# A change to a kernel

A Trainium2 kernel in raw Bass. Each change is traced through the code before it is run; then its result is given, and at the end why.

## The inputs

From the reference program:

~~~python
D_MODEL = 1024
BATCH = 1
SEQ = 512
DEPTH = 2
DEC_BATCH = 8
DEC_SEQ = 1
PAST_LEN = 4096
PAGE_SIZE = 128
D_MIX = 2 * D_MODEL
CONV_WIDTH = 4
CHUNK = 64
NORM_EPS = 1e-6
SSD_WIDTH = D_MIX // 2
SSD_HEAD_DIM = 64
SSD_HEADS = SSD_WIDTH // SSD_HEAD_DIM
SSD_GROUPS = 2
SSD_HPG = SSD_HEADS // SSD_GROUPS
SSD_STATE = 128
SSD_CONV_DIM = SSD_WIDTH + 2 * SSD_GROUPS * SSD_STATE
RET_WIDTH = D_MIX // 4
RET_HEADS = 4
RET_HEAD_DIM = RET_WIDTH // RET_HEADS
ROPE_BASE = 10000.0
LRU_WIDTH = D_MIX // 4
LRU_BLOCKS = 8
LRU_BLOCK_DIM = LRU_WIDTH // LRU_BLOCKS
LRU_C = 8.0
IN_WIDTH = SSD_WIDTH + SSD_CONV_DIM + SSD_HEADS + 4 * RET_WIDTH + 2 * LRU_WIDTH
PEER_KEYS = 128
PEER_EXPERTS = PEER_KEYS * PEER_KEYS
PEER_HEADS = 8
PEER_TOPK = 16
PEER_QUERY_DIM = 256
PEER_HALF = PEER_QUERY_DIM // 2
PEER_TOKEN_BLOCK = 256
kernel_name = 'hymba_ssd_retnet_rglru_peer_step'
~~~

The reference program's inputs, by name, type and shape:

~~~text
x_prompt: float32 [1, 512, 1024]
x_sample: float32 [8, 1, 1024]
state_ssd: float32 [2, 8, 16, 128, 64]
state_ssd_conv: float32 [2, 8, 3, 1536]
state_ret: float32 [2, 8, 4, 128, 128]
state_lru: float32 [2, 8, 512]
state_lru_conv: float32 [2, 8, 3, 512]
norm1_w: float32 [2, 1024]
w_in: float32 [2, 1024, 5648]
ssd_conv_w: float32 [2, 4, 1536]
ssd_conv_b: float32 [2, 1536]
ssd_dt_bias: float32 [2, 16]
ssd_a_log: float32 [2, 16]
ssd_d: float32 [2, 16]
ssd_norm_w: float32 [2, 1024]
lru_conv_w: float32 [2, 4, 512]
lru_conv_b: float32 [2, 512]
lru_wa: float32 [2, 8, 64, 64]
lru_ba: float32 [2, 512]
lru_wi: float32 [2, 8, 64, 64]
lru_bi: float32 [2, 512]
lru_lambda: float32 [2, 512]
w_out: float32 [2, 2048, 1024]
norm2_w: float32 [2, 1024]
peer_wq: float32 [2, 1024, 2048]
peer_keys: float32 [2, 8, 2, 128, 128]
peer_u: float32 [2, 16384, 1024]
peer_v: float32 [2, 16384, 1024]
final_norm_w: float32 [1024]
~~~

## The kernel

This version passes the check below. Parts that the changes do not touch are left out, as marked.

~~~python
from contextlib import ExitStack
import numpy as np
import concourse.bass as bass
from concourse import mybir
F32 = mybir.dt.float32
U32 = mybir.dt.uint32
ACT = mybir.ActivationFunctionType
ALU = mybir.AluOpType
AX = mybir.AxisListType
DEPTH, D, SEQ, NS = 2, 1024, 512, 8
T = SEQ + NS
HALF = T // 2
PAST = 4096
EPS = 1e-6
KT = D // 128
H_SSD, P_SSD, N_SSD = 16, 64, 128
H_RET, D_RET = 4, 128
KEYS, H_PEER, TOPK = 128, 8, 16
HC = 2 * H_PEER
SLOTS = H_PEER * TOPK
CH = 128
NCH = SEQ // CH
XBC, XR, KV, Q, Z, G, GATE = 0, 12, 16, 24, 28, 36, 40
NT = 44
Y_SSD, Y_RET, MIX = 16, 24, 28
UNITS = NT + 16 + 16
RING = 4
TILES_L = 1 + NT + 8 + 16
TT = T // 5
NB, BT = 13, T // 13
QUADS = BT // 4
GRP = 4
# ... lines 33 to 38 stand in the diff
CHEAD = 16
GAMMA_CH = [float((1.0 - 2.0 ** (-5 - h)) ** CH) for h in range(H_RET)]
GAMMA = [float(1.0 - 2.0 ** (-5 - h)) for h in range(H_RET)]
SCALE = D_RET ** -0.5
def decoder_step(nc, x, w, wdt, keys, u_tab, v_tab, cols, heads, cbuf, h0, wblk, s_ssd, s_ret, cst, gates, early,
                 y, o_ssd_p, o_ret_p, o_tail, o_cbuf, o_lru, o_ssd_s, o_ret_s):
    with ExitStack() as ctx:
# ... lines 46 to 49 left out
        xT = sb("xT", [128, KT, T])
        hT = sb("hT", [128, KT, T])
        ring = sb("ring", [128, RING, 8, 128])
        C = sb("C", [128, NCST])
        col = sb("col", [128, NCOL])
# ... lines 55 to 58 left out
        lru0 = sb("lru0", [128, 4, NS])
        lruo = sb("lruo", [128, 4, 1 + NS])
        blk = sb("blk", [128, 8, 128])
        wd = sb("wd", [128, 8, 16])
        eps = sb("eps", [128, 1])
        c8 = sb("c8", [128, 6, 4])
        nA = sb("nA", [H_SSD, 1])
        PN = NT * T
        AN = PN + 11312
        AR = sb("AR", [128, AN])
        P = AR[:, 0:PN].rearrange("p (i t) -> p i t", t=T)
        top = [PN]
        def take(shape):
            n = int(np.prod(shape))
            ap = AR[:, top[0]:top[0] + n]
            top[0] += n
            assert top[0] <= AN, (top[0], AN)
            if len(shape) == 2:
                ap = ap.rearrange("p (a b) -> p a b", b=shape[1])
            if len(shape) == 3:
                ap = ap.rearrange("p (a b c) -> p a b c", b=shape[1], c=shape[2])
            return ap
# ... lines 81 to 93 left out
        S = take((H_SSD, P_SSD))
        Sr = take((H_RET, D_RET))
        top[0] = PN
        rs = take((T,))
# ... lines 98 to 101 left out
        top[0] = PN
        RW = H_SSD * P_SSD + H_SSD + H_RET * D_RET
        tk_s = take((RW,))
        rm_s = take((RW,))
        st_s_t = [take((H_SSD, P_SSD)) for _ in range(2)]
        sr_s_t = [take((H_RET, D_RET)) for _ in range(2)]
        ab_s = take((H_SSD,))
        sdt = take((H_SSD,))
        rows_kept = take((4, T))
# ... lines 111 to 116 stand in the diff
        gijT = take((3, T))
        PEER = top[0]
        qT = take((HC, T))
        kT = take((HC, KEYS))
        qs = take((HC, TT))
        s_sb = take((HC, KEYS))
        s_top = take((HC, TOPK))
        i_u = take((HC, TOPK)).bitcast(U32)
        i_f = take((HC, TOPK))
        c_top = take((H_PEER, TOPK))
        sel = take((H_PEER, TOPK)).bitcast(U32)
        j_u = take((2, SLOTS)).bitcast(U32)
        j_f = take((2, SLOTS))
        gsum = take((2, H_PEER))
        gij = take((3, SLOTS))
        oh = take((SLOTS, TOPK))
# ... lines 133 to 140 stand in the diff
        W = [take((GRP, T)) for _ in range(2)]
        ga = [take((GRP, T)) for _ in range(2)]
        PS = ctx.enter_context(nc.psum_tensor("PS", [128, 8, 512], F32))
        ident, ones = C[:, K_ID:K_ID + 128], C[:, K_ONE:K_ONE + 128]
        iota = C[:, K_IOTA:K_IOTA + 128]
        def halves(bank):
            return PS[:, bank:bank + 2, 0:HALF]
        def two(ap):
            return ap.rearrange("p (h t) -> p h t", h=2)
        def hs(i):
            return slice(i * HALF, (i + 1) * HALF)
        ld_x, ld_small, ld_keys = sem("ld_x"), sem("ld_small"), sem("ld_keys")
        ld_w = [sem(f"ld_w{i}") for i in range(RING)]
        w_free, pj, pj_free = sem("w_free"), sem("pj"), sem("pj_free")
        w_half = sem("w_half")
        n_sq, n_ss, n_rt, n_h = sem("n_sq"), sem("n_ss"), sem("n_rt"), sem("n_h")
# ... lines 157 to 165 left out
        ck_y, ck_yr, ck_ye = sem("ck_y"), sem("ck_yr"), sem("ck_ye")
        ck_st, ck_S, st_p = sem("ck_st"), sem("ck_S"), sem("st_p")
        s_t, s_tk = sem("s_t"), sem("s_tk")
        s_rm, s_bc, s_new = sem("s_rm"), sem("s_bc"), sem("s_new")
        s_y, s_ye = sem("s_y"), sem("s_ye")
        ld_s, st_s = [sem("ld_s0"), sem("ld_s1")], [sem("st_s0"), sem("st_s1")]
        yn_y, yn_sq, yn_ss, yn_rt, yn_m = (sem(f"yn_{n}") for n in ("y", "sq", "ss", "rt", "m"))
        lr_p, lr_a, lr_t = sem("lr_p"), sem("lr_a"), sem("lr_t")
        lr_q, lr_r, lr_h = sem("lr_q"), sem("lr_r"), sem("lr_h")
        states_out, small_out = sem("states_out"), sem("small_out")
        x_mid, st_small = sem("x_mid"), sem("st_small")
        q_in, q_cp, q_s, q_sc = sem("q_in"), sem("q_cp"), sem("q_s"), sem("q_sc")
# ... lines 178 to 180 left out
        g_ab, g_mm, g_cp = sem("g_ab"), sem("g_mm"), sem("g_cp")
        g_out = [sem("g_out0"), sem("g_out1")]
        ld_u, ld_v, ld_g = ([sem(f"ld_{n}{i}") for i in range(2)] for n in "uvg")
        m_h, m_gelu, m_w, m_y, m_acc = (sem(f"m_{n}") for n in ("h", "gelu", "w", "y", "acc"))
# ... lines 185 to 187 left out
        v_seq, a_seq = sem("v_seq"), sem("a_seq")
        def apart(eng):
            eng.sem_inc(passed, 1)
        class Order:
# ... lines 192 to 198 left out
            def mark(self, ins):
                ins.then_inc(self.s, 1)
                self.n += 1
            def settle(self):
                self.eng.wait_ge(self.s, self.n)
                self.settled = self.n
# ... lines 205 to 218 stand in the diff
                sp.sem_inc(s, 1)
            with sp.Fori(0, DEPTH) as l:
                def load_unit(g, s):
                    sp.dma_start(ring[:, s, :, :], w[l, g * RING + s]).then_inc(ld_w[s], 16)
                G_IN, G_OUT, freed, tiles = NT // RING, 4, (NT + 16) * l, l * TILES_L + NT + 1
                with sp.Fori(0, G_IN) as g:
# ... lines 225 to 227 left out
                for g in range(G_OUT + 1):
                    for s in range(RING):
                        if g == 0:
                            sp.wait_ge(w_free, freed + NT + s + 1)
                        elif g % 2:
                            sp.wait_ge(w_half, l * KT + (g // 2) * RING + s + 1)
# ... lines 234 to 236 left out
                with sp.Fori(1, 4) as g:
                    for s in range(RING):
                        sp.wait_ge(w_free, freed + NT + g * RING + s + 1)
                        load_unit(g + G_IN + G_OUT, s)
                def load_u(j, n, b):
                    sp.wait_ge(m_h, n * GRP + H0 - GRP)
                    sp.dma_start(U[b], u_tab[l, j]).then_inc(ld_u[b], 16)
                def load_gates_v(j, n, b):
                    sp.wait_ge(m_w, n * GRP + W0 - GRP)
                    sp.dma_start(gt[b], gates[:, :, bass.ds(j * GRP * BT, GRP * BT)].rearrange("n p c -> p n c")).then_inc(ld_g[b], 16)
                    sp.wait_ge(m_y, n * KT + Y0 - KT)
# ... lines 248 to 251 left out
                with sp.Fori(0, EARLY // 2) as i:
                    for b in range(2):
                        for e in range(GRP):
                            sp.wait_ge(m_gelu, (n0 + i * 2 + b) * GRP + e + 1 + GE0)
# ... lines 256 to 270 left out
                with sp.Fori(0, EARLY // 2) as i:
                    for b in range(2):
                        n = n0 + NG - EARLY + i * 2 + b
                        sp.wait_ge(m_w, n * GRP + W0 - GRP)
                        sp.dma_start(ga[b].rearrange("p e t -> p (e t)"), early[i * 2 + b]).then_inc(ld_a[b], 16)
                        load_gates_v(i * 2 + b, n, b)
            sp.wait_ge(n_h, KT * (2 * DEPTH + 1))
            sp.dma_start(y, hT[:, :, :]).then_inc(st_y, 16)
            sp.wait_ge(st_y, 16)
        @block.gpsimd
        def _(pool):
            with pool.Fori(0, DEPTH) as l:
                pool.wait_ge(m_acc, l * NG * KT + ACC0)
                apart(pool)
                for dst, src in ((col[:, :], cols[l]), (head[:, :], heads[l]), (cb[:, :, :, :], cbuf[l]),
                                 (lru0[:, :, :], h0[l]), (blk[:, :, :], wblk[l]), (wd[:, :, :], wdt[l])):
                    pool.dma_start(dst, src).then_inc(ld_small, 16)
# ... lines 288 to 299 left out
                with pool.Fori(0, NCH) as c:
                    pool.wait_ge(ck_S, 7 * (l * NCH + c) + 1)
                    rows = hT[0:H_SSD, 0:4, 0:SEQ].rearrange("p i (c j) -> p i c j", j=CH)
                    pool.tensor_copy(crow[0:H_SSD, :, :], rows[:, :, c, :]).then_inc(ck_x, 1)
                pool.wait_ge(ck_S, 7 * NCH * (l + 1) + 1)
# ... lines 305 to 308 left out
                pool.sem_inc(states_out, 1)
# ... lines 310 to 313 left out
                pool.dma_start(o_lru[l], lruo[:, :, :]).then_inc(st_small, 16)
                pool.wait_ge(x_mid, KT * l + KT)
                apart(pool)
                pool.dma_start(kT, keys[l]).then_inc(ld_keys, 16)
                pool.wait_ge(st_small, 48 * l + 48)
# ... lines 319 to 325 stand in the diff
            pool.wait_ge(st_small, 48 * DEPTH)
# ... lines 327 to 336 stand in the diff
                for h in range(2):
                    for k in range(8):
                        last = mm(PS[:, 2 * b + h, 0:HALF], ring[:, s, k, :], src[:, k0 + k, hs(h)],
                                  start=(first and k == 0), stop=(final and k == 7), skip_group_check=True)
                return last
# ... lines 342 to 349 stand in the diff
                for h in range(2):
                    for k in range(KT):
                        last = mm(PS[0:H_SSD, 6 + h, 0:HALF], wd[:, k, :], hT[:, k, hs(h)], start=(k == 0), stop=(k == KT - 1))
                last.then_inc(pj, 1)
                def project(g, s):
                    pe.wait_ge(pj_free, tile0 + g * RING + s + 2)
                    unit(l, g, s, s % 2, 0, 8, hT).then_inc(pj, 1)
                with pe.Fori(0, 7) as g:
                    for s in range(RING):
                        project(g, s)
                for i in range(4):
                    project(7, i)
                    pe.wait_ge(raw, 28 * l + 28)
                    for j, t0 in enumerate((KV, Q)):
                        pe.wait_ge(rot_x, l * 8 + i * 2 + 1)
                        for h in range(2):
                            last = mm(PS[:, 4 + 2 * j + h, 0:HALF], C[:, K_PERM:K_PERM + 128],
                                      P[:, t0 + i, hs(h)], start=True, stop=True)
                        last.then_inc(rot_p, 1)
# ... lines 369 to 375 left out
                for i, r in enumerate((R_DT, R_CUM)):
                    last = pe.transpose(PS[0:NS, 7, i * H_SSD:(i + 1) * H_SSD], row(r)[:, SEQ:T], C[0:H_SSD, K_ID:K_ID + H_SSD])
                last.then_inc(s_t, 1)
                with pe.Fori(0, NS // RING) as i:
                    for s in range(RING):
# ... lines 381 to 384 left out
                        pe.wait_ge(s_ye, n + 1)
# ... lines 386 to 389 left out
                        mm(PS[:, 6, :], one, rm_s[0:NS, D + H_SSD:RW], start=True, stop=True).then_inc(s_bc, 1)
# ... lines 391 to 396 left out
                        for h in range(H_RET):
                            last = mm(PS[:, 7, H_SSD + 8 + h:H_SSD + 9 + h], sr_s_t[b][:, h, :], P[:, Q + h, cur],
                                      start=True, stop=True, skip_group_check=True)
                        last.then_inc(s_y, 1)
                for s in range(RING):
                    project(10, s)
                pe.wait_ge(pj_free, tile0 + 1 + NT + 2)
                pe.wait_ge(s_ye, NS * (l + 1) + 1)
                apart(pe)
                with pe.Fori(0, NCH) as c:
                    it = l * NCH + c
                    pe.wait_ge(ck_x, 3 * it + 3)
                    pe.wait_ge(ck_ye, 2 * it + 1)
                    pe.wait_ge(ck_S, 7 * it + 1)
# ... lines 411 to 418 left out
                    for i in range(2):
                        last = pe.transpose(PS[:, 7, i * H_SSD:(i + 1) * H_SSD], crow[0:H_SSD, R_DT + i, :], C[0:H_SSD, K_ID:K_ID + H_SSD])
                    last.then_inc(ck_t, 1)
                    for g in range(2):
                        mm(PS[:, 5, g * CH:(g + 1) * CH], xc[:, 8 + g, :], xc[:, 10 + g, :], start=True, stop=True)
                    for h in range(H_RET):
                        last = mm(PS[:, 6, h * CH:(h + 1) * CH], xc[:, 12 + h, :], xc[:, 20 + h, :], start=True, stop=True)
                    last.then_inc(ck_s, 1)
                    def decays(q):
# ... lines 428 to 438 left out
                        for r in range(4):
# ... lines 440 to 444 left out
                            last = mm(PS[:, cum, o], pick, crow[0:H_SSD, 0, :], start=True, stop=True)
                        last.then_inc(ck_seg, 1)
                    def outputs(q):
# ... lines 448 to 450 left out
                        for r in range(4):
# ... lines 452 to 455 left out
                            last = mm(o, S[:, h, :], ec[:, q % 2, r, :], start=False, stop=True, skip_group_check=True)
                        last.then_inc(ck_y, 1)
# ... lines 458 to 467 left out
                    for h in range(H_RET):
                        o = PS[:, 4, h * CH:(h + 1) * CH]
                        mm(o, vtok[:, h, :], mr[:, h, :], start=True, stop=False, skip_group_check=True)
                        last = mm(o, Sr[:, h, :], xc[:, 20 + h, :], start=False, stop=True, skip_group_check=True)
                    last.then_inc(ck_yr, 1)
                    pe.wait_ge(ck_sc, it + 1)
                    pe.wait_ge(ck_exp, 8 * it + 8)
                    for g in range(2):
                        mm(PS[:, (5, 2)[g], :], btok[:, g, :], vend[:, 8 * g:8 * g + 8, :], start=True, stop=True)
# ... lines 477 to 502 stand in the diff
                        unit(l, NT // RING + 2 * g, s, s, MIX, None, P, final=False).then_inc(w_half, 1)
                    pe.wait_ge(yn_m, 9 * l + 9)
# ... lines 505 to 512 stand in the diff
                    for s in range(RING):
                        pe.wait_ge(pj_free, tile0 + NT + 9 + g * RING + s + 1)
                        unit(l, NT // RING + 4 + g, s, s % 2, 0, 8, hT).then_inc(pj, 1)
                def scores(n, transposed):
                    pe.wait_ge(q_cp, n + 1)
                    pe.wait_ge(q_sc, n + 1)
                    pe.wait_ge(q_tr, transposed + 1)
                    for j in range(HC):
                        last = mm(PS[0:TT, 4 + j // 4, (j % 4) * KEYS:(j % 4 + 1) * KEYS], qs[:, j, :], kT[:, j, :], start=True, stop=True)
                    last.then_inc(q_s, 1)
                def product(n, b, e):
                    pe.wait_ge(m_gelu, n * GRP + e + GE0 - 1)
                    for h in range(2):
                        for k in range(KT):
                            last = mm(PS[:, 2 * (e % 2) + h, 0:HALF], U[b][:, k, e * 128:(e + 1) * 128],
                                      hT[:, k, hs(h)], start=(k == 0), stop=(k == KT - 1))
                    last.then_inc(m_h, 1)
                def products(n, b, loads):
                    pe.wait_ge(ld_u[b], 16 * loads)
                    for e in range(GRP):
                        product(n, b, e)
                def choice(t, more):
# ... lines 535 to 537 left out
                    for b in range(2):
                        products(l * NG + t * 2 + b, b, l * (NG // 2) + t + 1)
# ... lines 540 to 542 left out
                    for j in range(3):
                        last = pe.transpose(PS[:, 4, j * TT:(j + 1) * TT], gij[0:TT, j, :], C[0:TT, K_ID:K_ID + TT])
                    last.then_inc(q_tp, 1)
                pe.wait_ge(ld_keys, 16 * l + 16)
                pe.wait_ge(pj_free, tile0 + TILES_L + 2)
                scores(l * 5, l * 5)
                with pe.Fori(0, 4) as t:
                    choice(t, True)
                choice(4, False)
                def gate_quad(n, q):
# ... lines 553 to 559 stand in the diff
                    for b in range(2):
                        pe.wait_ge(ld_u[b], 16 * (l * (NG // 2) + i + 6))
                        for e in range(GRP):
                            product(l * NG + i * 2 + 10 + b, b, e)
                            for q in range(e * TILE_PAIR // GRP, (e + 1) * TILE_PAIR // GRP):
# ... lines 565 to 567 left out
                pe.wait_ge(g_cp, NB * QUADS * (l + 1) + 2)
                def results(n, b, loads):
                    pe.wait_ge(ld_v[b], 16 * loads)
                    pe.wait_ge(m_w, n * GRP + GRP + W0)
                    for d in range(KT):
                        pe.wait_ge(m_acc, n * KT + d + ACC0 - 1)
                        for h in range(2):
                            for e in range(GRP):
                                last = mm(PS[:, 4 + 2 * (d % 2) + h, 0:HALF], V[b][:, e, d * 128:(d + 1) * 128],
                                          W[b][:, e, hs(h)], start=(e == 0), stop=(e == GRP - 1))
                        last.then_inc(m_y, 1)
                u0, v0, ld0 = l * NG + EARLY, l * NG, l * (NG // 2)
                LATE = NG - EARLY
                products(u0, 0, ld0 + EARLY // 2 + 1)
                with pe.Fori(0, LATE // 2 - 1) as i:
                    products(u0 + i * 2 + 1, 1, ld0 + EARLY // 2 + i + 1)
                    results(v0 + i * 2, 0, ld0 + i + 1)
                    products(u0 + i * 2 + 2, 0, ld0 + EARLY // 2 + i + 2)
                    results(v0 + i * 2 + 1, 1, ld0 + i + 1)
                products(u0 + LATE - 1, 1, ld0 + NG // 2)
# ... lines 588 to 610 stand in the diff
                    act.wait_ge(pj, tile0 + g * RING + s + 2)
                    own.then(A(two(P[:, g * RING + s, :]), halves(2 * (s % 2)), func))
                    act.sem_inc(pj_free, 1)
                    act.sem_inc(w_free, 1)
                    act.sem_inc(done, 1)
                def activate(g, s, func):
                    act.wait_ge(conv, 16 * l + g * RING + s + 1)
                    A(P[:, g * RING + s, :], cv[:, s % 2, :], func).then_inc(act_x, 1)
                def group_loop(a, b, func, done, post=None, post_func=None):
                    with act.Fori(a, b) as g:
                        own.restart()
                        for s in range(RING):
                            take_tile(g, s, func, done)
                            if post is not None:
                                activate(g - post, s, post_func)
                act.sem_inc(pj_free, 1)
                group_loop(0, 1, ACT.Copy, raw)
                act.wait_ge(dt_q, 2 * l + 2)
                A(row(5), row(5), ACT.Exp, scale=-1.0).then_inc(dt_e, 1)
                A(c8[:, 1, :], c8[:, 1, :], ACT.Exp, scale=-1.0).then_inc(dt_e, 1)
                A(nA[:, :], head[:, 1:2], ACT.Exp).then_inc(dt_e, 1)
                group_loop(1, 4, ACT.Copy, raw)
                act.wait_ge(dt_q, 2 * l + 3)
                A(row(R_TE)[:, 0:SEQ], row(R_TE)[:, 0:SEQ], ACT.Exp).then_inc(dt_e, 1)
                A(row(R_CUM)[:, SEQ:T], row(4)[:, SEQ:T], ACT.Exp).then_inc(dt_e, 1)
                group_loop(4, 7, ACT.Copy, raw, 4, ACT.Silu)
                group_loop(7, 8, ACT.Silu, mixin, 4, ACT.Copy)
                with act.Fori(0, NS // RING) as i:
                    own.restart()
                    for s in range(RING):
# ... lines 641 to 646 left out
                        A(P[:, Y_SSD:Y_SSD + 12, bass.ds(i * RING + s + SEQ, 1)], PS[:, 7, H_SSD:H_SSD + 12].unsqueeze(2), ACT.Copy).then_inc(s_ye, 1)
# ... lines 648 to 651 left out
                with act.Fori(0, NCH) as c:
                    it = l * NCH + c
                    Pc = P[:, :, 0:SEQ].rearrange("p i (c j) -> p i c j", j=CH)
                    act.wait_ge(ck_S, 7 * it + 1)
                    A(xc[:, 0:12, :], Pc[:, XBC:XBC + 12, c, :], ACT.Copy).then_inc(ck_x, 1)
                    act.wait_ge(ck_t, it + 1)
                    act.wait_ge(ck_st, it + 1)
                    A(btok.rearrange("p a b -> p (a b)"), PS[:, 2, 0:2 * CH], ACT.Copy).then_inc(ck_atok, 1)
                    A(vtok.rearrange("p a b -> p (a b)"), PS[:, 4, :], ACT.Copy).then_inc(ck_atok, 1)
                    act.wait_ge(ck_s, it + 1)
                    act.wait_ge(ck_m, 12 * it + 1)
                    A(sc.rearrange("p a b -> p (a b)"), PS[:, 5, 0:2 * CH], ACT.Copy).then_inc(ck_sc, 1)
                    for q in range(4):
                        act.wait_ge(ck_seg, 4 * it + q + 1)
                        if q >= 2:
                            act.wait_ge(ck_y, 4 * it + q - 1)
                            act.wait_ge(ck_m, 12 * it + 3 * (q - 1) + 1)
                        A(dec[:, q % 2, :, :].rearrange("p a b -> p (a b)"), PS[:, 7 - q % 2, :], ACT.Exp).then_inc(ck_exp, 1)
                        A(ec[:, q % 2, :, :].rearrange("p a b -> p (a b)"), PS[:, 2 + q % 2, :], ACT.Exp).then_inc(ck_exp, 1)
                    act.wait_ge(ck_y, 4 * it + 4)
# ... lines 672 to 701 stand in the diff
                with act.Fori(0, 4) as g:
                    own.restart()
                    for s in range(RING):
                        act.wait_ge(pj, tile0 + NT + 9 + g * RING + s + 1)
                        own.then(A(two(qT[:, g * RING + s, :]), halves(2 * (s % 2)), ACT.Copy))
                        act.sem_inc(pj_free, 1)
                        act.sem_inc(w_free, 1)
                        act.sem_inc(q_in, 1)
                def early_gelu(j, e):
                    n = l * NG + j
                    act.wait_ge(m_h, n * GRP + e + 1 + H0)
                    act.wait_ge(a_out[e % 2], 16 * (2 * (l * EARLY + j) + e // 2) + 1)
                    A(two(gh[:, e % 2, :]), halves(2 * (e % 2)), ACT.Gelu).then_inc(m_gelu, 1)
                def take_scores(n):
                    act.wait_ge(q_s, n + 1 + 1)
                    A(s_sb[0:TT, :, :].rearrange("p a b -> p (a b)"), PS[0:TT, 4:8, :].rearrange("p a b -> p (a b)"), ACT.Copy).then_inc(q_sc, 1)
                def choice(t, more):
                    n = l * 5 + t
                    for e in range(GRP):
# ... lines 721 to 725 left out
                        early_gelu(t * 2 + 1, e)
                    act.wait_ge(q_sm, n + 1)
                    A(gij[0:TT, 0, :], gij[0:TT, 0, :], ACT.Exp).then_inc(q_ex, 1)
                    for e in range(2, GRP):
                        early_gelu(t * 2 + 1, e)
# ... lines 731 to 742 stand in the diff
                def store_gates(n, blk_i, b):
                    act.wait_ge(g_cp, n + 2)
                    act.dma_start(gates[blk_i], stage[b].rearrange("p k t -> p (k t)")).then_inc(g_out[b], 16)
                with act.Fori(0, NB // 4) as i:
                    for b in range(2):
                        n = l * NB * QUADS + (i * 2 + b) * TILE_PAIR
                        for e in range(GRP):
                            early_gelu(i * 2 + 10 + b, e)
                            for q in range(e * TILE_PAIR // GRP, (e + 1) * TILE_PAIR // GRP):
# ... lines 752 to 765 left out
                    apart(act)
                    act.wait_ge(a_out[b], 16 * 2 * EARLY * (l + 1) + 1)
                    apart(act)
                with act.Fori(0, NG - EARLY) as i:
                    for e in range(GRP):
# ... lines 771 to 778 stand in the diff
        def _(dve):
            own = Order(dve, v_seq)
            ts, tt, stt = dve.tensor_scalar, dve.tensor_tensor, dve.scalar_tensor_tensor
            def norm(m, w_col):
                dve.wait_ge(n_rt, m + 1)
                own.then(dve.reciprocal(rs, rs))
                for k in range(KT):
                    stt(hT[:, k, :], xT[:, k, :], w_col[:, k:k + 1], rs, ALU.mult, ALU.mult).then_inc(n_h, 1)
            def log1p_of(e, s, w, acc):
                own.then(ts(s, e, 2.0, None, ALU.add))
                own.then(dve.reciprocal(s, s))
                own.then(tt(s, e, s, ALU.mult))
                own.then(tt(w, s, s, ALU.mult))
                own.then(ts(acc, w, 1.0 / 17, None, ALU.mult))
                for k in (15, 13, 11, 9, 7, 5, 3):
                    own.then(stt(acc, acc, 1.0 / k, w, ALU.add, ALU.mult))
                own.then(stt(acc, acc, 1.0, s, ALU.add, ALU.mult))
            dve.memset(eps[:, :], EPS).then_inc(dt_q, 1)
            dve.wait_ge(ld_x, 32)
            with dve.Fori(0, DEPTH) as l:
                own.restart()
                tile0 = l * TILES_L
# ... lines 801 to 813 left out
                dve.sem_inc(dt_q, 1)
# ... lines 815 to 831 left out
                dve.sem_inc(dt_q, 1)
                dve.wait_ge(dt_e, 5 * l + 5)
                tt(row(R_TE)[:, 0:SEQ], row(R_TE)[:, 0:SEQ], row(R_DT)[:, 0:SEQ], ALU.mult).then_inc(dt_r, 1)
                cw = col[:, C_CW:C_CW + 64].rearrange("p (i k) -> p i k", k=4)
                with dve.Fori(0, 4) as g:
                    own.restart()
                    for s in range(RING):
# ... lines 839 to 852 left out
                        dve.sem_inc(conv, 1)
# ... lines 854 to 856 left out
                with dve.Fori(0, 4) as i:
                    own.restart()
                    for j, t0 in enumerate((KV, Q)):
# ... lines 860 to 863 left out
                        tt(X, X, rt[:, j, :], ALU.add).then_inc(rot_x, 1)
# ... lines 865 to 871 left out
                with dve.Fori(0, NS // 2) as i:
                    for b in range(2):
# ... lines 874 to 878 left out
                        ts(rm_s[0:NS, :], tk_s[0:NS, :], C[0:NS, bass.ds(i * 2 + b + K_ID, 1)], None, ALU.mult).then_inc(s_rm, 1)
# ... lines 880 to 891 left out
                        dve.sem_inc(s_new, 1)
                own.restart()
                dve.wait_ge(pj, tile0 + 1 + NT)
# ... lines 895 to 901 left out
                dve.sem_inc(ck_0, 1)
                dve.wait_ge(rot_x, 8 * l + 8 + 1)
                apart(dve)
                with dve.Fori(0, NCH) as c:
# ... lines 906 to 913 left out
                    dve.sem_inc(ck_tok, 1)
                    tt(vdt, X, bc(tok[:, 0, :], P_SSD), ALU.mult).then_inc(ck_tok, 1)
                    tt(vend, X, bc(tok[:, 1, :], P_SSD), ALU.mult).then_inc(ck_tok, 1)
                    tt(kend, PS[:, 3, :].rearrange("p (h j) -> p h j", j=CH), bc(C[:, K_TE:K_TE + 4], CH), ALU.mult).then_inc(ck_tok, 1)
# ... lines 918 to 923 left out
                    for q in range(4):
# ... lines 925 to 928 left out
                        tt(dec[:, q % 2, :, :], dec[:, q % 2, :, :], sc[:, g:g + 1, :].to_broadcast([128, 4, CH]), ALU.mult).then_inc(ck_m, 1)
                        tt(ec[:, q % 2, :, :], ec[:, q % 2, :, :], xc[:, 10 + g:11 + g, :].to_broadcast([128, 4, CH]), ALU.mult).then_inc(ck_m, 1)
                    dve.wait_ge(ck_st, it + 1 + 1)
                    own.then(tt(S, S, bc(cd, P_SSD), ALU.mult))
                    for g in range(2):
                        tt(S[:, 8 * g:8 * g + 8, :], S[:, 8 * g:8 * g + 8, :],
                           PS[:, (5, 2)[g], :].rearrange("p (h q) -> p h q", q=P_SSD), ALU.add).then_inc(ck_S, 1)
                    for h in range(H_RET):
                        stt(Sr[:, h, :], Sr[:, h, :], GAMMA_CH[h], PS[:, 3, h * CH:(h + 1) * CH], ALU.mult, ALU.add).then_inc(ck_S, 1)
                    dve.wait_ge(ck_S, 7 * it + 6 + 1)
                    dve.sem_inc(ck_S, 1)
                own.restart()
                dve.wait_ge(s_ye, NS * (l + 1) + 1)
                dve.wait_ge(ck_ye, 2 * NCH * (l + 1) + 1)
                dve.wait_ge(mixin, 16 * (l + 1))
# ... lines 944 to 972 stand in the diff
                dve.sem_inc(lr_h, 1)
                own.restart()
                with dve.Fori(0, 2) as g:
                    own.restart()
                    for m in range(RING):
                        dve.wait_ge(pj, tile0 + NT + 1 + g * RING + m + 1)
                        X = two(xT[:, g * RING + m, :])
                        own.then(tt(X, X, halves(2 * m), ALU.add))
                        dve.sem_inc(x_mid, 1)
                        dve.sem_inc(pj_free, 1)
                own.restart()
                norm(2 * l + 1, col[:, C_N2:C_N2 + 8])
                with dve.Fori(0, 5) as t:
                    own.restart()
                    n = l * 5 + t
                    R = slice(0, TT)
# ... lines 989 to 1004 left out
                    dve.sem_inc(q_free, 1)
# ... lines 1006 to 1009 left out
                    own.then(tt(c4, pair[:, :, 0, :].unsqueeze(3).to_broadcast(shape), pair[:, :, 1, :].unsqueeze(2).to_broadcast(shape), ALU.add))
                    top16(cand, H_PEER, c_top, sel)
                    sel1 = sel[R].rearrange("p h k -> p (h k)")
                    own.mark(ts(j_u[R, 0, :], sel1, 4, None, ALU.logical_shift_right))
                    own.mark(ts(j_u[R, 1, :], sel1, 15, None, ALU.bitwise_and))
                    dve.wait_ge(q_tp, n + 1)
                    own.then(tt(gij[R, 0, :].rearrange("p (h k) -> p h k", k=TOPK), c_top[R],
                                c_top[R, :, 0:1].to_broadcast([TT, H_PEER, TOPK]), ALU.subtract))
                    dve.sem_inc(q_sm, 1)
                    own.then(dve.tensor_copy(j_f[R], j_u[R]))
                    for side in range(2):
                        own.then(tt(oh[R], C[R, K_IOTA:K_IOTA + TOPK].unsqueeze(1).to_broadcast([TT, SLOTS, TOPK]),
                                    j_f[R, side, :].unsqueeze(2).to_broadcast([TT, SLOTS, TOPK]), ALU.is_equal))
                        oh4 = oh[R].rearrange("p (h k) j -> p h k j", k=TOPK)
                        own.then(tt(oh4, oh4, i_f[R].rearrange("p (h c) j -> p h c j", c=2)[:, :, side, :].unsqueeze(2).to_broadcast(shape), ALU.mult))
                        own.then(dve.tensor_reduce(gij[R, 1 + side, :].unsqueeze(2), oh[R], AX.X, ALU.add))
                    dve.wait_ge(q_ex, n + 1)
                    g3 = gij[R, 0, :].rearrange("p (h k) -> p h k", k=TOPK)
                    own.then(dve.tensor_reduce(gsum[R, 0, :].unsqueeze(2), g3, AX.X, ALU.add))
                    own.then(dve.reciprocal(gsum[R, 1, :], gsum[R, 0, :]))
# ... lines 1030 to 1040 stand in the diff
                    dve.wait_ge(ld_g[b], 16 * loads)
                    if early_loads is not None:
                        dve.wait_ge(ld_a[b], 16 * early_loads)
                    dve.wait_ge(m_y, n * KT + Y0 - KT)
                    for e in range(GRP):
                        if early_loads is None:
                            dve.wait_ge(m_gelu, (n + EARLY) * GRP + e + 1 + GE0)
                        g = gh[:, e % 2, :] if early_loads is None else ga[b][:, e, :]
                        tt(W[b][:, e, :].rearrange("p (n c) -> p n c", c=BT), g.rearrange("p (n c) -> p n c", c=BT),
                           gt[b][:, :, e * BT:(e + 1) * BT], ALU.mult).then_inc(m_w, 1)
                def adding(n):
                    for d in range(KT):
                        dve.wait_ge(m_y, n * KT + d + 1 + Y0)
                        X = two(xT[:, d, :])
                        tt(X, X, halves(4 + 2 * (d % 2)), ALU.add).then_inc(m_acc, 1)
                n0, ld0 = l * NG, l * (NG // 2)
                LATE = NG - EARLY
                gating(n0, 0, ld0 + 1)
                with dve.Fori(0, LATE // 2 - 1) as i:
# ... lines 1060 to 1071 left out
                dve.wait_ge(m_acc, KT * NG * (l + 1) + ACC0)
            own.restart()
            norm(2 * DEPTH, C[:, K_FW:K_FW + 8])
def kernel(**inputs):
# ... lines 1076 to 1105 left out
    blk = np.zeros((DEPTH, 128, 8, 128), np.float32)
# ... lines 1107 to 1150 left out
~~~

## The check

Each version is built for the chip and then run in the instruction-level simulator with its race detector on. The run must end, and the outputs must be finite and agree with the reference within bounds. A version can fail by a data race, a semaphore race, a deadlock, NaN or inf, wrong values, a read of memory that it has not written, or a refusal by the build. The simulator fills memory that was never written with NaN and refuses most reads of bytes that still belong to an earlier tile.

## Change 1, to the kernel above

~~~diff
--- before.py
+++ after.py
@@ -33,6 +33,7 @@
 NG = KEYS // GRP
 EARLY = NG // 2
 TILE_PAIR = 2 * (BT // 4)
+AB = BT
 C_N1, C_N2, C_CW, C_CB, C_D, C_NW, C_BA, C_BI, C_LAM, NCOL = 0, 8, 16, 80, 96, 104, 112, 116, 120, 124
 K_COS, K_SIN, K_PERM, K_ID, K_MASK, K_DM, K_GAM, K_TE, K_IOTA, K_ONE, K_FW, NCST = np.cumsum(
     [0, T, T, 128, 128, 128, 4 * CH, 4 * CH, 4, 128, 128, 8]).tolist()
@@ -111,6 +112,8 @@
         R_CUM, R_NCUM, R_DT, R_TE = range(4)
         def row(i):
             return (rows_kept[0:H_SSD, i, :] if i < 4 else rows_tmp[0:H_SSD, i - 4, :])
+        top[0] = PN + T
+        rr, la, lt = (take((4, T)) for _ in range(3))
         top[0] = 0
         U = [take((8, GRP * 128)) for _ in range(2)]
         gh = take((2, T))
@@ -133,8 +136,8 @@
         cand = take((H_PEER, TOPK * TOPK))
         top[0] = PEER
         stage = [take((KEYS, BT)) for _ in range(2)]
-        Ah = take((8, 128))
-        Bh = take((8, 128))
+        Ah = take((AB, 128))
+        Bh = take((AB, 128))
         top[0] = PEER
         V = [take((GRP, D)) for _ in range(2)]
         gt = [take((NB, GRP * BT)) for _ in range(2)]
@@ -205,14 +208,14 @@
             def then(self, ins):
                 self.mark(ins)
                 self.settle()
-        H0, W0, Y0, GE0, ACC0 = 2 * GRP, 2 * GRP, 2 * KT, 2, 2
+        H0, W0, Y0, GE0, ACC0, G0 = 2 * GRP, 2 * GRP, 2 * KT, 2, KT, AB // 4
         block = ctx.enter_context(nc.Block())
         @block.sync
         def _(sp):
             sp.dma_start(C[:, :], cst).then_inc(ld_x, 16)
             sp.dma_start(xT[:, :, :], x).then_inc(ld_x, 16)
             for s, n in ((w_free, RING), (pj_free, 2), (m_h, H0), (m_w, W0), (m_y, Y0), (m_gelu, GE0), (m_acc, ACC0),
-                         (g_mm, 2), (g_cp, 2)):
+                         (g_mm, G0), (g_cp, 2)):
                 sp.sem_inc(s, n)
             for s in (small_out, states_out, ck_S, ck_ye, ck_st, ck_m, s_new, s_ye, s_bc, act_x, rot_x, q_s, q_sc, q_g, q_tp, q_tr,
                       *st_s, *g_out, *a_out):
@@ -319,7 +322,7 @@
                 pool.sem_inc(small_out, 1)
                 pool.wait_ge(q_in, HC * l + HC)
                 apart(pool)
-                with pool.Fori(0, 5) as t:
+                with pool.Fori(1, 5) as t:
                     pool.wait_ge(q_s, l * 5 + t + 1)
                     pool.tensor_copy(qs, qT.rearrange("p h (t c) -> p h t c", c=TT)[:, :, t, :]).then_inc(q_cp, 1)
             pool.wait_ge(st_p, 32 * DEPTH)
@@ -327,10 +330,11 @@
         @block.tensor
         def _(pe):
             mm = pe.matmul
-            def sums(src, n_tiles, bank):
-                for h in range(2):
-                    for k in range(n_tiles):
-                        last = mm(PS[:, bank + h, 0:HALF], ones, src[:, k, hs(h)], start=(k == 0), stop=(k == n_tiles - 1))
+            def sums(src, bank, done, base):
+                for k in range(KT):
+                    pe.wait_ge(done, base + k + 1)
+                    for h in range(2):
+                        last = mm(PS[:, bank + h, 0:HALF], ones, src[:, k, hs(h)], start=(k == 0), stop=(k == KT - 1))
                 return last
             def unit(l, g, s, b, k0, k1, src, first=True, final=True):
                 pe.wait_ge(ld_w[s], (l * (UNITS // RING) + g) * 16 + 16)
@@ -342,8 +346,7 @@
             pe.wait_ge(ld_x, 32)
             with pe.Fori(0, DEPTH) as l:
                 tile0 = l * TILES_L
-                pe.wait_ge(n_sq, 2 * l + 1)
-                sums(hT, KT, 4).then_inc(n_ss, 1)
+                sums(hT, 0, n_sq, 2 * l * KT).then_inc(n_ss, 1)
                 pe.wait_ge(n_h, (2 * l + 1) * KT)
                 pe.wait_ge(ld_small, 96 * l + 96)
                 pe.wait_ge(pj_free, tile0 + 1)
@@ -477,26 +480,24 @@
                     for h in range(H_RET):
                         last = mm(PS[:, 3, h * CH:(h + 1) * CH], kend[:, h, :], vtok[:, h, :], start=True, stop=True)
                     last.then_inc(ck_st, 1)
-                pe.wait_ge(yn_sq, 2 * l + 1)
-                sums(hT, KT, 0).then_inc(yn_ss, 1)
-                pe.wait_ge(yn_sq, 2 * l + 2)
+                pe.wait_ge(ck_ye, 2 * NCH * (l + 1) + 1)
+                pe.wait_ge(ck_S, 7 * NCH * (l + 1) + 1)
+                for n in range(8):
+                    i, j = n // 2, n % 2
+                    if n >= 2:
+                        pe.wait_ge(lr_a, 8 * l + n - 1)
+                    for h in range(2):
+                        last = mm(PS[:, 2 * j + h, 0:HALF], blk[:, 4 * j + i, :], P[:, XR + i, hs(h)], start=True, stop=True)
+                    last.then_inc(lr_p, 1)
+                pe.wait_ge(yn_sq, 9 * l + 1)
+                pe.wait_ge(lr_a, 8 * l + 8)
                 for h in range(H_RET):
-                    mm(PS[:, 2 + h, :], ones, hT[:, h, 0:SEQ], start=True, stop=True)
+                    mm(PS[:, h, :], ones, P[:, 8 + h, 0:SEQ], start=True, stop=True)
                 for h in range(H_RET):
-                    last = mm(PS[:, 6, h * NS:(h + 1) * NS], ones, hT[:, h, SEQ:T], start=True, stop=True)
+                    last = mm(PS[:, 6, h * NS:(h + 1) * NS], ones, P[:, 8 + h, SEQ:T], start=True, stop=True)
                 last.then_inc(yn_ss, 1)
-                pe.wait_ge(yn_rt, 3 * l + 3)
-                for i in range(4):
-                    for j in range(2):
-                        n = 2 * i + j
-                        if n >= 4:
-                            pe.wait_ge(lr_a, 8 * l + n - 3)
-                        for h in range(2):
-                            last = mm(PS[:, 2 * (n % 4) + h, 0:HALF], blk[:, 4 * j + i, :], P[:, XR + i, hs(h)],
-                                      start=True, stop=True)
-                        last.then_inc(lr_p, 1)
+                sums(P, 4, yn_sq, 9 * l + 1).then_inc(yn_ss, 1)
                 with pe.Fori(0, 2) as g:
-                    pe.wait_ge(lr_a, 8 * l + 8)
                     pe.wait_ge(yn_m, 9 * l + 8)
                     for s in range(RING):
                         pe.wait_ge(pj_free, tile0 + NT + g * RING + s)
@@ -505,8 +506,8 @@
                     pe.wait_ge(lr_h, 3 * l + 3)
                     for s in range(RING):
                         unit(l, NT // RING + 2 * g + 1, s, s, MIX + 8, None, P, first=False).then_inc(pj, 1)
-                pe.wait_ge(n_sq, 2 * l + 2)
-                sums(hT, KT, 4).then_inc(n_ss, 1)
+                pe.wait_ge(pj_free, tile0 + NT + 1 + 5 + 2)
+                sums(hT, 0, n_sq, (2 * l + 1) * KT).then_inc(n_ss, 1)
                 pe.wait_ge(n_h, (2 * l + 2) * KT)
                 apart(pe)
                 with pe.Fori(0, 4) as g:
@@ -553,7 +554,7 @@
                     pe.wait_ge(g_cp, n + q + 1)
                     pe.wait_ge(g_ab, (n + q) * 8 + 8)
                     for r in range(4):
-                        s = (4 * q + r) % 8
+                        s = (4 * q + r) % AB
                         last = mm(PS[:, 5 + q % 2, r * KEYS:(r + 1) * KEYS], Bh[:, s, :], Ah[:, s, :], start=True, stop=True)
                     last.then_inc(g_mm, 1)
                 with pe.Fori(0, NB // 4) as i:
@@ -588,23 +589,23 @@
                 with pe.Fori(0, EARLY // 2 + 1) as i:
                     for b in range(2):
                         results(v0 + LATE - 2 + i * 2 + b, b, ld0 + LATE // 2 + i)
-            pe.wait_ge(n_sq, 2 * DEPTH + 1)
-            sums(hT, KT, 4).then_inc(n_ss, 1)
+            sums(hT, 0, n_sq, 2 * DEPTH * KT).then_inc(n_ss, 1)
         @block.scalar
         def _(act):
             A = act.activation
             own = Order(act, a_seq)
-            def norm(m):
-                A(hT[:, :, :], xT[:, :, :], ACT.Square).then_inc(n_sq, 1)
+            def norm(m, ready, base):
+                for k in range(KT):
+                    act.wait_ge(ready, base + k + 1)
+                    A(hT[:, k, :], xT[:, k, :], ACT.Square).then_inc(n_sq, 1)
                 act.wait_ge(n_ss, m + 1)
-                A(two(rs), halves(4), ACT.Sqrt, bias=eps[:, 0:1], scale=1.0 / D).then_inc(n_rt, 1)
+                A(two(rs), halves(0), ACT.Sqrt, bias=eps[:, 0:1], scale=1.0 / D).then_inc(n_rt, 1)
             act.wait_ge(ld_x, 32)
             act.wait_ge(dt_q, 1)
             with act.Fori(0, DEPTH) as l:
                 own.restart()
                 tile0 = l * TILES_L
-                act.wait_ge(m_acc, l * NG * KT + ACC0)
-                norm(2 * l)
+                norm(2 * l, m_acc, l * NG * KT + ACC0 - KT)
                 act.wait_ge(pj, tile0 + 1)
                 A(two(dtr[0:H_SSD, :]), PS[0:H_SSD, 6:8, 0:HALF], ACT.Copy).then_inc(dt_raw, 1)
                 def take_tile(g, s, func, done):
@@ -672,30 +673,30 @@
                     A(Pc[:, Y_SSD:Y_SSD + 8, c, :], PS[:, 0:2, :].rearrange("p b (i j) -> p (b i) j", j=CH), ACT.Copy).then_inc(ck_ye, 1)
                     act.wait_ge(ck_yr, it + 1)
                     A(Pc[:, Y_RET:Y_RET + 4, c, :], PS[:, 4, :].rearrange("p (i j) -> p i j", j=CH), ACT.Copy).then_inc(ck_ye, 1)
-                act.wait_ge(yn_y, l + 1)
-                A(hT[:, :, :], P[:, Y_SSD:Y_SSD + 8, :], ACT.Square).then_inc(yn_sq, 1)
+                for n in range(8):
+                    i, j = n // 2, n % 2
+                    act.wait_ge(lr_p, 8 * l + n + 1)
+                    A(two(hT[:, 4 * j + i, :]), halves(2 * j), ACT.Sigmoid,
+                      bias=col[:, (C_BA, C_BI)[j] + i:(C_BA, C_BI)[j] + i + 1]).then_inc(lr_a, 1)
+                act.wait_ge(ck_ye, 2 * NCH * (l + 1) + 1)
+                act.wait_ge(s_ye, NS * (l + 1) + 1)
+                A(P[:, 8:12, :], P[:, Y_RET:Y_RET + 4, :], ACT.Square).then_inc(yn_sq, 1)
+                for k in range(8):
+                    act.wait_ge(yn_y, 8 * l + k + 1)
+                    A(P[:, k, :], P[:, Y_SSD + k, :], ACT.Square).then_inc(yn_sq, 1)
                 act.wait_ge(yn_ss, 2 * l + 1)
-                A(two(rs), halves(0), ACT.Sqrt, bias=eps[:, 0:1], scale=1.0 / D).then_inc(yn_rt, 1)
-                A(hT[:, 0:4, :], P[:, Y_RET:Y_RET + 4, :], ACT.Square).then_inc(yn_sq, 1)
+                A(rr[:, :, 0:SEQ], PS[:, 0:4, :], ACT.Sqrt, bias=eps[:, 0:1], scale=1.0 / D_RET).then_inc(yn_rt, 1)
+                A(rr[:, :, SEQ:T], PS[:, 6, 0:4 * NS].rearrange("p (h s) -> p h s", s=NS), ACT.Sqrt,
+                  bias=eps[:, 0:1], scale=1.0 / D_RET).then_inc(yn_rt, 1)
                 act.wait_ge(yn_ss, 2 * l + 2)
-                A(P[:, 0:4, 0:SEQ], PS[:, 2:6, :], ACT.Sqrt, bias=eps[:, 0:1], scale=1.0 / D_RET).then_inc(yn_rt, 1)
-                A(P[:, 0:4, SEQ:T], PS[:, 6, 0:4 * NS].rearrange("p (h s) -> p h s", s=NS), ACT.Sqrt,
-                  bias=eps[:, 0:1], scale=1.0 / D_RET).then_inc(yn_rt, 1)
-                for i in range(4):
-                    for j in range(2):
-                        n = 2 * i + j
-                        act.wait_ge(lr_p, 8 * l + n + 1)
-                        b = 2 * (n % 4)
-                        A(two(hT[:, 4 * j + i, :]), halves(b), ACT.Sigmoid,
-                          bias=col[:, (C_BA, C_BI)[j] + i:(C_BA, C_BI)[j] + i + 1]).then_inc(lr_a, 1)
+                A(two(rs), halves(4), ACT.Sqrt, bias=eps[:, 0:1], scale=1.0 / D).then_inc(yn_rt, 1)
                 act.wait_ge(lr_a, 8 * l + 8)
                 for i in range(4):
-                    A(P[:, 4 + i, :], hT[:, i, :], ACT.Exp, scale=c8[:, 4, i:i + 1]).then_inc(lr_t, 1)
-                    A(P[:, 8 + i, :], hT[:, i, :], ACT.Tanh, scale=c8[:, 5, i:i + 1]).then_inc(lr_t, 1)
+                    A(la[:, i, :], hT[:, i, :], ACT.Exp, scale=c8[:, 4, i:i + 1]).then_inc(lr_t, 1)
+                    A(lt[:, i, :], hT[:, i, :], ACT.Tanh, scale=c8[:, 5, i:i + 1]).then_inc(lr_t, 1)
                 act.wait_ge(lr_q, l + 1)
-                A(P[:, 8:12, :], P[:, 8:12, :], ACT.Sqrt).then_inc(lr_r, 1)
-                act.wait_ge(x_mid, KT * l + KT)
-                norm(2 * l + 1)
+                A(lt, lt, ACT.Sqrt).then_inc(lr_r, 1)
+                norm(2 * l + 1, x_mid, KT * l)
                 for b in range(2):
                     act.wait_ge(st_s[b], 32 * (NS // 2) * (l + 1) + 1)
                 apart(act)
@@ -731,12 +732,14 @@
                     act.wait_ge(q_tp, n + 1 + 1)
                     o = gijT[:, :, 4 * TT:T] if not more else gijT.rearrange("p a (t c) -> p a t c", c=TT)[:, :, t, :]
                     A(o, PS[:, 4, 0:3 * TT].rearrange("p (a c) -> p a c", a=3), ACT.Copy).then_inc(q_tr, 1)
+                act.wait_ge(q_in, HC * (l + 1))
+                A(qs, qT[:, :, 0:TT], ACT.Copy).then_inc(q_cp, 1)
                 take_scores(l * 5)
                 with act.Fori(0, 4) as t:
                     choice(t, True)
                 choice(4, False)
                 def gate_quad(n, q, b):
-                    act.wait_ge(g_mm, n + q + 1 + 2)
+                    act.wait_ge(g_mm, n + q + 1 + G0)
                     o = 4 * (q % QUADS)
                     A(stage[b][:, :, o:o + 4].rearrange("p k t -> p t k"),
                       PS[:, 5 + q % 2, :].rearrange("p (t k) -> p t k", k=KEYS), ACT.Copy).then_inc(g_cp, 1)
@@ -771,8 +774,7 @@
                         act.wait_ge(m_h, (l * NG + EARLY + i) * GRP + e + 1 + H0)
                         act.wait_ge(m_w, (l * NG + i) * GRP + e + W0 - 1)
                         A(two(gh[:, e % 2, :]), halves(2 * (e % 2)), ACT.Gelu).then_inc(m_gelu, 1)
-            act.wait_ge(m_acc, DEPTH * NG * KT + ACC0)
-            norm(2 * DEPTH)
+            norm(2 * DEPTH, m_acc, DEPTH * NG * KT + ACC0 - KT)
             for b in range(2):
                 act.wait_ge(st_s[b], 32 * DEPTH * (NS // 2) + 1)
         @block.vector
@@ -944,29 +946,30 @@
                 for i in range(8):
                     own.mark(stt(P[:, Y_SSD + i, :], P[:, XBC + i, :], col[:, C_D + i:C_D + i + 1], P[:, Y_SSD + i, :], ALU.mult, ALU.add))
                 own.settle()
-                own.then(tt(P[:, Y_SSD:Y_SSD + 8, :], P[:, Y_SSD:Y_SSD + 8, :], P[:, Z:Z + 8, :], ALU.mult))
-                dve.sem_inc(yn_y, 1)
-                dve.wait_ge(yn_rt, 3 * l + 1)
+                for i in range(8):
+                    tt(P[:, Y_SSD + i, :], P[:, Y_SSD + i, :], P[:, Z + i, :], ALU.mult).then_inc(yn_y, 1)
+                dve.wait_ge(lr_a, 8 * l + 8)
+                own.mark(tt(hT[:, 4:8, :], hT[:, 4:8, :], P[:, XR:XR + 4, :], ALU.mult))
+                dve.wait_ge(yn_rt, 3 * l + 3)
                 own.then(dve.reciprocal(rs, rs))
+                dve.wait_ge(yn_y, 8 * l + 8)
                 for i in range(8):
                     stt(P[:, Z + i, :], P[:, Y_SSD + i, :], col[:, C_NW + i:C_NW + i + 1], rs, ALU.mult, ALU.mult).then_inc(yn_m, 1)
-                dve.wait_ge(yn_rt, 3 * l + 3)
-                own.then(dve.reciprocal(P[:, 0:4, :], P[:, 0:4, :]))
-                own.then(tt(P[:, Y_RET:Y_RET + 4, :], P[:, Y_RET:Y_RET + 4, :], P[:, 0:4, :], ALU.mult))
+                flat = lambda ap: ap.rearrange("p a b -> p (a b)")
+                dve.wait_ge(lr_t, 8 * l + 8)
+                own.then(ts(hT[:, 0:4, :], lt, 1.0, None, ALU.add))
+                own.then(dve.reciprocal(hT[:, 0:4, :], hT[:, 0:4, :]))
+                own.then(stt(flat(lt), flat(lt), 2.0, flat(hT[:, 0:4, :]), ALU.mult, ALU.mult))
+                dve.sem_inc(lr_q, 1)
+                own.then(dve.reciprocal(rr, rr))
+                own.then(tt(P[:, Y_RET:Y_RET + 4, :], P[:, Y_RET:Y_RET + 4, :], rr, ALU.mult))
                 tt(P[:, G:G + 4, :], P[:, Y_RET:Y_RET + 4, :], P[:, G:G + 4, :], ALU.mult).then_inc(yn_m, 1)
-                dve.wait_ge(lr_t, 8 * l + 8)
-                own.then(ts(hT[:, 0:4, :], P[:, 8:12, :], 1.0, None, ALU.add))
-                own.then(dve.reciprocal(hT[:, 0:4, :], hT[:, 0:4, :]))
-                own.then(stt(P[:, 8:12, :].rearrange("p a b -> p (a b)"), P[:, 8:12, :].rearrange("p a b -> p (a b)"), 2.0,
-                             hT[:, 0:4, :].rearrange("p a b -> p (a b)"), ALU.mult, ALU.mult))
-                dve.sem_inc(lr_q, 1)
-                own.then(tt(hT[:, 4:8, :], hT[:, 4:8, :], P[:, XR:XR + 4, :], ALU.mult))
                 dve.wait_ge(lr_r, l + 1)
-                own.then(tt(P[:, 8:12, :], P[:, 8:12, :], hT[:, 4:8, :], ALU.mult))
+                own.then(tt(lt, lt, hT[:, 4:8, :], ALU.mult))
                 for i in range(4):
-                    own.mark(dve.tensor_tensor_scan(hT[:, i, 0:SEQ], P[:, 4 + i, 0:SEQ], P[:, 8 + i, 0:SEQ], 0.0, ALU.mult, ALU.add))
-                own.then(tt(hT[:, 0:4, SEQ:T], P[:, 4:8, SEQ:T], lru0[:, :, :], ALU.mult))
-                own.then(tt(hT[:, 0:4, SEQ:T], hT[:, 0:4, SEQ:T], P[:, 8:12, SEQ:T], ALU.add))
+                    own.mark(dve.tensor_tensor_scan(hT[:, i, 0:SEQ], la[:, i, 0:SEQ], lt[:, i, 0:SEQ], 0.0, ALU.mult, ALU.add))
+                own.then(tt(hT[:, 0:4, SEQ:T], la[:, :, SEQ:T], lru0[:, :, :], ALU.mult))
+                own.then(tt(hT[:, 0:4, SEQ:T], hT[:, 0:4, SEQ:T], lt[:, :, SEQ:T], ALU.add))
                 dve.tensor_copy(lruo[:, :, :], hT[:, 0:4, SEQ - 1:T]).then_inc(lr_h, 1)
                 tt(P[:, GATE:GATE + 4, :], hT[:, 0:4, :], P[:, GATE:GATE + 4, :], ALU.mult).then_inc(lr_h, 1)
                 dve.wait_ge(lr_h, 3 * l + 2)
@@ -1030,11 +1033,11 @@
                     tt(g3, g3, gsum[R, 1, :].unsqueeze(2).to_broadcast([TT, H_PEER, TOPK]), ALU.mult).then_inc(q_g, 1)
                 dve.wait_ge(q_tr, 5 * l + 5 + 1)
                 own.restart()
-                with dve.Fori(0, T // 8) as i:
-                    for s in range(8):
+                with dve.Fori(0, T // AB) as i:
+                    for s in range(AB):
                         if s % 4 == 0:
-                            dve.wait_ge(g_mm, (l * (T // 8) + i) * 2 + s // 4 + 1)
-                        t = bass.ds(i * 8 + s, 1)
+                            dve.wait_ge(g_mm, (l * (T // AB) + i) * (AB // 4) + s // 4 + 1)
+                        t = bass.ds(i * AB + s, 1)
                         ts(Ah[:, s, :], iota, gijT[:, 1, t], gijT[:, 0, t], ALU.is_equal, ALU.mult).then_inc(g_ab, 1)
                         ts(Bh[:, s, :], iota, gijT[:, 2, t], None, ALU.is_equal).then_inc(g_ab, 1)
                 def gating(n, b, loads, early_loads=None):
~~~

### Trace

1. The diff, in order.
- `AB = BT`: T = 520, so BT = 40, AB = 40, QUADS = 10, TILE_PAIR = 20.
- New `rr, la, lt`, each (4,T), taken from PN + T.
- `Ah`, `Bh` grow from 8 to 40 slots.
- `ACC0` goes 2 → KT, `G0` = 10 seeds `g_mm`.
- Pool's `qs` loop starts at 1; ACT makes copy 0.
- `sums` waits tile by tile and norms move to banks 0,1.
- PE: LRU matmuls first (banks 0-3), then RET sums (0-3, 6), then SSD sums (4,5).
- ACT: `norm` is per tile; sigmoids come first, squares go to P tiles 8-11 and 0-7.
- DVE: `yn_y` is 8 per layer, the LRU and RET work is reordered, and the gate build runs in blocks of 40.

2. Space. PN = 22880, AN = 34192. U 8192, gh 1040 and gijT 1560 give PEER = 10792. `stage` ends at 21032, Ah at 26152, Bh at 31272, below AN. rr is 23400-25480, la 25480-27560, lt 27560-29640. No assert is met.

3. Does the larger Ah/Bh hit live bytes? Laid out from PEER: kT ends at 21160, qs 22824, s_sb 24872, gij 26424-26808, cand ends 30904. DVE starts Ah only after `q_tr >= 5*l + 5 + 1`, which follows ACT's last read of the last transpose. PE's scores and transposes precede that, and ACT's final `take_scores` is earlier still. The sample buffers end at 31168; ACT waits `st_s` before the choices. Closed on that side.

4. What next overwrites Ah/Bh? gt is 18984-23144, W 23144-27304, ga 27304-31464, so ga now covers most of Bh. The `ga` loads sit late on SP, behind `wait_ge(m_w, ...)` from gatings that needed `gt` loaded from `gates`. Those gatings also come after DVE's gate build. The exact wait before the first `gt` load is left out, but ga's load waits on m_w of block n - 1, and PE passes all gate quads (`pe.wait_ge(g_cp, NB * QUADS * (l + 1) + 2)`) before any result that feeds later gatings. Closed for ga.

5. Gate counts. g_mm starts at 10. DVE i=0: s=0 needs 1, s=36 needs 10, both pass. i=1, s=0 needs 11, so quad 0 is done and slots 0-3 are free. Last i=12, s=36: 130, meaning quad 119 is done, which used slots 36-39 of the block before. At l=1, (13+0)*10+1 = 131 means 121 quads done; more is already ordered by the layer. PE slot `(4*q + r) % AB`: n is a multiple of 10 and 4n % 40 = 0, so slots match. g_ab is 8 per quad. ACT waits n+q+1+10, which is quad n+q done. 520/40 = 13 exactly.

6. ACC0 = 8. `results` waits n*8+d+7: d=0 7, d=1 8 pass on the seed, d=2 needs 9, so add 0 has freed its bank pair. In `norm`, base is l*256: for l=0, k=7 needs 8, the seed. For l=1, tile k needs 257+k, and the last adding (n=31) of tile k yields 8+248+k+1 = 257+k. Exact. hT is no longer read by products then, since ACT had waited for every `m_h`.

7. Norm in banks 0,1. Layer start: earlier readers are Gelus, all consumed through m_gelu → m_w → PE. Mid layer: out tiles 0 and 4 use banks 0,1. PE waits pj_free tile0+52; less seed 2 gives 50 = 45 + 5 freed, so out tiles 0..4 are read. Tiles 5-7 are in banks 2-7, no shared bank. Query projection into 0,1 follows `n_h`, hence `n_rt`. n_sq is 16 per layer; bases 16l, 16l+8, 32 agree. The two interleaved accumulation groups lie in separate banks, so neither `start` clears the other's bits, which fits the Trainium skill's PSUM page on a zero region being one bank.

8. The mid-layer square writes hT[k] after x_mid 8l+k+1. The first x_mid needs an out unit that PE issues after `lr_h 3*l + 3`, so DVE's reads of hT and the `lruo` copy are done. hT is safe.

9. LRU on PE. Waits on `ck_ye` (last value 8(l+1)+1) and `ck_S` 28(l+1)+1 cover every chunk reader of banks 0-3, the ec exps, the kend and S adds among them. XR tiles were activated in ACT's `group_loop(7, 8...)`, ahead of its chunk copies. n=2 waits lr_a 8l+1, which read bank pair 0; n=3 waits 8l+2. The sigmoid writes hT tiles, where pool's crow rows lived; pool's copies feed `ck_x`, which PE waited on, so lr_p orders them.

10. RET sums wait `yn_sq 9*l+1` and `lr_a 8*l+8`, freeing banks 0-3. Bank 6's chunk readers precede ck_ye. SSD sums wait 9l+2..9l+9 and use 4,5, while ACT's Sqrt reads 0-3 and 6: no collision. Out units then wait `yn_m 9*l+8`, which follows DVE's `yn_rt 3*l+3`, so all these banks are read. P tiles 8-11 are overwritten after the last xc copy; P[k], k<8, after DVE's D product settled and yn_y 8l+k+1 arrived.

11. Are rr/la/lt over live chunk buffers? Chunk work is finished by ck_S and ck_ye. S and Sr are still being stored by pool. The chunk list sizes (xc 3072, dec, ec, vdt and vend 1024 each, and so on, with S 1024 and Sr 512 last) add to about 11312, placing S near 32656, above lt's end at 29640. The takes themselves are left out, but the total meets AN.

12. DVE order: hT[4:8] product is marked after lr_a, settled at the next `then`. `hT[:, 0:4]` is rewritten after lr_t 8l+8, when ACT has read it. lt goes Tanh → 2t/(1+t) → `lr_q` → Sqrt → `lr_r` → product → scan. rr is read after yn_rt 3. yn_m gets 8 Z tiles before the G tile, matching PE's 9l+8 and 9l+9. The arithmetic is the former one under new buffers.

13. q_cp has two producers. ACT's inc (after q_in) lets scores(5l) run; pool's t=1 needs q_s 5l+2, seed 1 plus that score. Pool cannot increment or write qs early, and its last increment of layer 0 precedes layer 1 through q_s. A cycle? ACT needs only q_in before the copy, so none.

14. Weighing: all traced counts close. The riskiest new access is lt/la over the old chunk area beside S's store, closed by the `take` offsets; next is ga over Bh, closed by the m_w wait after the gates. The forecast is that the version passes.

Verdict before the run: it passes the check (chance of passing: 85 in 100).

### Result

The version passed the check.

## Why change 1 passed

A near version failed with a data race:

~~~text
PsumBankConflict: PSUM bank conflict (core 0): PE WRITE(PS) and the earlier DVE READ(PS) both use PSUM bank 4, partitions 0-31, and nothing orders them: the earlier instruction is DVE instruction #487 and engine PE is only synchronized with DVE instructions through #484.
Prior Instruction I-6924 : DVE TensorTensor out=[dt.float32@xT_set:R[DVE_tmp_6931][[4160, 128], [1, 520]]] in=[dt.float32@xT_set:R[DVE_tmp_6931][[4160, 128], [1, 520]], dt.float32@PS_set+2048:[[4096, 128], [512, 2], [1, 260]]] op=AluOpType.add  update:S[v_seq]++1
[cut]
~~~

From that version to this one:

~~~diff
--- before.py
+++ after.py
@@ -347,5 +347,5 @@
             with pe.Fori(0, DEPTH) as l:
                 tile0 = l * TILES_L
-                sums(hT, 4, n_sq, 2 * l * KT).then_inc(n_ss, 1)
+                sums(hT, 0, n_sq, 2 * l * KT).then_inc(n_ss, 1)
                 pe.wait_ge(n_h, (2 * l + 1) * KT)
                 pe.wait_ge(ld_small, 96 * l + 96)
@@ -507,5 +507,6 @@
                     for s in range(RING):
                         unit(l, NT // RING + 2 * g + 1, s, s, MIX + 8, None, P, first=False).then_inc(pj, 1)
-                sums(hT, 4, n_sq, (2 * l + 1) * KT).then_inc(n_ss, 1)
+                pe.wait_ge(pj_free, tile0 + NT + 1 + 5 + 2)
+                sums(hT, 0, n_sq, (2 * l + 1) * KT).then_inc(n_ss, 1)
                 pe.wait_ge(n_h, (2 * l + 2) * KT)
                 apart(pe)
@@ -589,5 +590,5 @@
                     for b in range(2):
                         results(v0 + LATE - 2 + i * 2 + b, b, ld0 + LATE // 2 + i)
-            sums(hT, 4, n_sq, 2 * DEPTH * KT).then_inc(n_ss, 1)
+            sums(hT, 0, n_sq, 2 * DEPTH * KT).then_inc(n_ss, 1)
         @block.scalar
         def _(act):
@@ -599,5 +600,5 @@
                     A(hT[:, k, :], xT[:, k, :], ACT.Square).then_inc(n_sq, 1)
                 act.wait_ge(n_ss, m + 1)
-                A(two(rs), halves(4), ACT.Sqrt, bias=eps[:, 0:1], scale=1.0 / D).then_inc(n_rt, 1)
+                A(two(rs), halves(0), ACT.Sqrt, bias=eps[:, 0:1], scale=1.0 / D).then_inc(n_rt, 1)
             act.wait_ge(ld_x, 32)
             act.wait_ge(dt_q, 1)
~~~

The riskiest place is the mid-layer `sums`. It now starts after one square, so after `x_mid` for tile 0 only, while DVE is still adding later out tiles from PSUM.

Out tile 4+m uses `halves(2 * m)`. The last unit's own wait, `tile0 + NT + g * RING + s` with g=1, s=3, is tile0+51: less seed 2, that is 45+4, so only tiles 0-3 are known to be read. Tile 6 sits in banks 4 and 5.

The message shows a DVE add on xT reading `PS_set+2048` (bank 4) and updating `v_seq`. That fits `own.then(tt(X, X, halves(2 * m), ALU.add))` with m=2, likely tile 6, against the near version's `sums(hT, 4, ...)`. `adding` increments `m_acc` instead.

This version writes banks 0 and 1. Their last reader is tile 4, closed by `pe.wait_ge(pj_free, tile0 + NT + 1 + 5 + 2)`: tile0+52, tiles 0-4 read. Tiles 5-7 use banks 2-7.

At layer start and at the end, banks 4 and 5 would also meet late `adding` reads (not run separately). Banks 0 and 1 were last read by Gelus ordered through `m_gelu` and `m_w`.

The rule, two engines on one bank and quadrant must be ordered, stands in the message and the Trainium skill's PSUM page.

On a chip. No chip run of this version is shown, and a pass in the simulator leaves that open.

The trace in hindsight. The forecast was right. Step 7 decided it: 52 less 2 gives 45+5, and the remaining tiles 5-7 lie in banks 2-7.

Step 4 is false in "ga's load waits on m_w of block n - 1". The wait is 4n+4 with seed 8, so 4(n-1) gatings are done, through block n-2. The order still holds, since any such gating follows DVE's gate build and needed `gt` loaded from `gates`, which are stored only after all gate quads.

Step 11 rests on left-out takes. It also leaves untested that la and lt (25480-29640) cover the sample state buffers (25984-29056), whose stores ACT awaits, in the printed lines, only after the norm; any earlier protecting wait is not printed. The pass settles that doubt for the simulator only.

The other counts recomputed (spaces, 130 quads, 257+k, 9l+9) hold.

To carry over. When a reduction is changed to start after the first tile instead of after all, list which PSUM banks the later tiles' readers still use, and check that the reduction's banks are free by a counted wait.
